# A change to a kernel

A Trainium2 kernel in raw Bass. Each change is traced through the code before it is run; then its result is given, and at the end why.

## The inputs

From the reference program:

~~~python
D_MODEL = 1024
BATCH = 1
SEQ = 1024
DEPTH = 1
DEC_BATCH = 8
DEC_SEQ = 4
PAST_LEN = 8192
PAGE_SIZE = 128
CONV_WIDTH = D_MODEL
CONV_K = 3
GDN_HEADS = 8
GDN_DK = 128
GDN_DV = 128
GDN_CONV_K = 4
GDN_CHUNK = 64
GDN_QK = GDN_HEADS * GDN_DK
GDN_V = GDN_HEADS * GDN_DV
GDN_CONV_CH = 2 * GDN_QK + GDN_V
MEM_TOKENS = 256
MEM_HEADS = 4
MEM_HEAD_DIM = D_MODEL // MEM_HEADS
MEM_Q = MEM_HEADS * MEM_HEAD_DIM
PEER_HEADS = 8
PEER_N_KEYS = 128
PEER_N_EXPERTS = PEER_N_KEYS * PEER_N_KEYS
PEER_D_KEY = 256
PEER_D_HALF = PEER_D_KEY // 2
PEER_TOPK = 16
PEER_BLOCK = 256
N_BRANCHES = 3
EPS = 1e-6
SPLITS = (CONV_WIDTH, CONV_WIDTH, CONV_WIDTH,
          GDN_QK, GDN_QK, GDN_V, GDN_V, GDN_HEADS, GDN_HEADS,
          MEM_Q, N_BRANCHES * D_MODEL)
IN_COLS = 3 * CONV_WIDTH + 2 * GDN_QK + 2 * GDN_V + 2 * GDN_HEADS + MEM_Q + N_BRANCHES * D_MODEL
kernel_name = 'hybrid_conv_gdn_mem_peer_step'
~~~

The reference program's inputs, by name, type and shape:

~~~text
x_prompt: float32 [1, 1024, 1024]
x_sample: float32 [8, 4, 1024]
mem_prompt: float32 [1, 256, 1024]
cache_mem_k: float32 [1, 8, 256, 4, 256]
cache_mem_v: float32 [1, 8, 256, 4, 256]
state_conv: float32 [1, 8, 2, 1024]
state_gdn_conv: float32 [1, 8, 3, 3072]
state_gdn: float32 [1, 8, 8, 128, 128]
norm_mix_g: float32 [1, 1024]
w_in: float32 [1, 1024, 11280]
conv_w: float32 [1, 3, 1024]
gdn_conv_w: float32 [1, 4, 3072]
gdn_a_log: float32 [1, 8]
gdn_dt_bias: float32 [1, 8]
gdn_norm_g: float32 [1, 128]
mem_norm_g: float32 [1, 1024]
w_mem_kv: float32 [1, 1024, 2048]
w_br_conv: float32 [1, 1024, 1024]
w_br_gdn: float32 [1, 1024, 1024]
w_br_mem: float32 [1, 1024, 1024]
w_out: float32 [1, 1024, 1024]
norm_ffn_g: float32 [1, 1024]
peer_w_q: float32 [1, 1024, 2048]
peer_sub_keys: float32 [1, 2, 8, 128, 128]
peer_u: float32 [1, 16384, 1024]
peer_v: float32 [1, 16384, 1024]
final_norm_g: float32 [1024]
~~~

## The kernel

This version passes the check below. Parts that the changes do not touch are left out, as marked.

~~~python
from contextlib import ExitStack
import concourse.bass as bass
from concourse import mybir
P = 128
F32 = mybir.dt.float32
F32R = mybir.dt.float32r
I32 = mybir.dt.int32
U32 = mybir.dt.uint32
ALU = mybir.AluOpType
ACT = mybir.ActivationFunctionType
X = mybir.AxisListType.X
ds = bass.ds
D = 1024
KT = D // P
# ... lines 15 to 17 left out
N = TP + NS
NCH = 3
CH = N // NCH
NT = 9
# ... lines 22 to 26 left out
TOPK = 16
# ... lines 28 to 35 left out
MIX, FFN, FINAL, MEM = range(4)
# ... lines 37 to 40 left out
def chunk(c):
    return slice(c * CH, (c + 1) * CH)
# ... lines 43 to 46 left out
        ps = ctx.enter_context(nc.psum_tensor("ps_const", [P, 2, 512], F32))
# ... lines 48 to 112 left out
def turn_rows(nc, k, rows_dram, xT, n_tiles, name, save=None):
    total = rows_dram.shape[0]
    with ExitStack() as ctx:
        rows = ctx.enter_context(nc.sbuf_tensor(name + "_rows", [P, 2, D], F32))
        ps = ctx.enter_context(nc.psum_tensor(name + "_ps", [P, 2, 2, 512], F32))
        landed = [nc.alloc_semaphore(f"{name}_landed{s}") for s in range(2)]
# ... lines 119 to 152 left out
def norm_channels(nc, k, xT, gain, width, name, high=None, low=None, out=None, wt=None, first_tiles=()):
# ... lines 154 to 156 left out
        sq = ctx.enter_context(nc.sbuf_tensor(name + "_sq", [P, 2, width], F32))
        root = ctx.enter_context(nc.sbuf_tensor(name + "_root", [P, width], F32))
        rinv = ctx.enter_context(nc.sbuf_tensor(name + "_rinv", [P, width], F32))
        full = out if out is not None else ctx.enter_context(nc.sbuf_tensor(name + "_full", [P, 2, width], F32))
        ps = ctx.enter_context(nc.psum_tensor(name + "_ps", [P, nch, 512], F32))
        squared = nc.alloc_semaphore(name + "_squared")
        summed = nc.alloc_semaphore(name + "_summed")
        rooted = nc.alloc_semaphore(name + "_rooted")
        inverted = nc.alloc_semaphore(name + "_inverted")
        normed = nc.alloc_semaphore(name + "_normed")
        high_made = nc.alloc_semaphore(name + "_high")
        low_made = nc.alloc_semaphore(name + "_low")
# ... lines 169 to 219 left out
        def sem(n):
            return nc.alloc_semaphore(f"{name}_{n}")
# ... lines 222 to 225 left out
        self.landed = [sem("landed0"), sem("landed1")]
        self.high_made = sem("high_made")
        self.low_made = sem("low_made")
        self.product_done = sem("product_done")
        self.passed = sem("passed")
    def allocate(self, nc, ctx, name):
        self.raw = ctx.enter_context(nc.sbuf_tensor(name + "_raw", [P, 2, KT, P], F32))
        self.high = [ctx.enter_context(nc.sbuf_tensor(f"{name}_high{s}", [P, KT, P], F32R)) for s in range(2)]
        self.low = [ctx.enter_context(nc.sbuf_tensor(f"{name}_low{s}", [P, KT, P], F32R)) for s in range(2)]
def load_weights(sp, wt, dram, column, w, s, first=False):
    if not first:
        sp.wait_ge(wt.low_made, w - 1)
    sp.dma_start(wt.raw[:, s, :, :], dram[:, ds(column, P)].rearrange("(k p) c -> p k c", p=P)).then_inc(wt.landed[s], 16)
def pass_waits(eng, passed):
    eng.sem_inc(passed, 1)
def cut_weights(pool, wt, s, turn, w, first=False):
    pool.wait_ge(wt.landed[s], 16 * turn + 16)
    if not first:
        pool.wait_ge(wt.product_done, w - 1)
        pass_waits(pool, wt.passed)
    pool.tensor_copy(wt.high[s][:, :, :], wt.raw[:, s, :, :]).then_inc(wt.high_made, 1)
    pool.wait_ge(wt.high_made, w + 1)
    pool.tensor_tensor(wt.low[s][:, :, :], wt.raw[:, s, :, :], wt.high[s][:, :, :].bitcast(F32),
                       ALU.subtract).then_inc(wt.low_made, 1)
def multiply(pe, wt, high, low, banks, s, rows=P, cut=None):
    for n in range(NCH):
        for kk in range(KT):
            if cut and n == 0:
                pe.wait_ge(cut[0], cut[1] + kk + 1)
            for a, b in ((wt.high[s], high), (wt.high[s], low), (wt.low[s], high)):
                last = pe.matmul(banks[0:rows, n, 0:CH], a[:, kk, 0:rows], b[:, kk, chunk(n)],
                                 start=(kk == 0 and a is wt.high[s] and b is high),
                                 stop=(kk == KT - 1 and a is wt.low[s]))
        if n == NCH - 1:
            last.then_inc(wt.product_done, 1)
class Steps:
    def __init__(self, eng, sem, base=0):
        self.eng, self.sem, self.base, self.n = eng, sem, base, 0
# ... lines 264 to 275 left out
    for name, tiles, _ in RUNS:
# ... lines 277 to 281 left out
        def sb(name, shape, dt=F32):
            return ctx.enter_context(nc.sbuf_tensor(name, shape, dt))
        def sem(name):
            return nc.alloc_semaphore(name)
        ps = ctx.enter_context(nc.psum_tensor("p_in", [P, 2, 4, 512], F32))
# ... lines 287 to 522 left out
        def sem(name):
            return nc.alloc_semaphore(name)
# ... lines 525 to 527 left out
        ps = ctx.enter_context(nc.psum_tensor("kv_ps", [P, 4, 512], F32))
        landed = [sem(f"kv_landed{s}") for s in range(4)]
        product_done, kept, turned, rows_kept, out_done = (sem("kv_" + n) for n in ("product", "kept", "turned", "rows", "out"))
# ... lines 531 to 581 left out
        def sb(name, shape, dt=F32):
            return ctx.enter_context(nc.sbuf_tensor(name, shape, dt))
        def sem(name):
            return nc.alloc_semaphore("ap_" + name)
        q = sb("ap_q", [P, 2, KT, P])
        probs = sb("ap_probs", [P, 2, MH, M])
        top, bias, total, inv = (sb("ap_" + n, [P, 2, MH]) for n in ("top", "bias", "total", "inv"))
# ... lines 589 to 593 left out
        landed = [sem("landed0"), sem("landed1")]
        stored = [sem("stored0"), sem("stored1")]
        scored, topped, biased, raised, own, normed, turned, kept, summed, out_kept = (
            sem(n) for n in ("scored", "topped", "biased", "raised", "own", "normed", "turned", "kept", "summed", "out_kept"))
# ... lines 598 to 708 left out
        def sb(name, shape, dt=F32):
            return ctx.enter_context(nc.sbuf_tensor(name, shape, dt))
        def sem(name):
            return nc.alloc_semaphore("as_" + name)
# ... lines 713 to 716 left out
        top, bias, total, inv = (sb("as_" + n, [P, 1]) for n in ("top", "bias", "total", "inv"))
# ... lines 718 to 722 left out
        q_in, zeroed, padded, turned, kept, kept_act, scored, summed, out_kept, stored = (
            sem(n) for n in ("q_in", "zeroed", "padded", "turned", "kept", "kept_act", "scored", "summed", "out_kept", "stored"))
# ... lines 725 to 817 left out
def decay_sums(nc, k):
    with ExitStack() as ctx:
        def sem(name):
            return nc.alloc_semaphore("sums_" + name)
        ps = ctx.enter_context(nc.psum_tensor("sums_ps", [P, 3, NT * H], F32))
        summed, masked, done = sem("summed"), sem("masked"), sem("done")
# ... lines 824 to 850 left out
def delta_prompt(nc, k, io, tmp, S_seq, S_seq_in):
    chunks = TP // P
    NL = len(LEVELS)
    with ExitStack() as ctx:
        def sb(name, dt=F32):
            return [ctx.enter_context(nc.sbuf_tensor(f"dp_{name}{g}", [P, HG, P], dt)) for g in range(2)]
        def sem(name):
            return nc.alloc_semaphore("dp_" + name)
        qkv = ctx.enter_context(nc.sbuf_tensor("dp_qkv", [P, 2, 3, H, P], F32))
# ... lines 860 to 870 left out
        banks = ctx.enter_context(nc.psum_tensor("dp_ps", [P, 2, 4, HG, P], F32))
        landed = [sem("landed0"), sem("landed1")]
# ... lines 873 to 899 left out
            def store(i, s):
                t = 2 * i + s
                for g in range(2):
                    sp.wait_ge(m["y_ready"], 2 * t + g + 1)
                    sp.dma_start(tmp["yb"][:, g * HG:(g + 1) * HG, ds(t * P, P)], y[:, g, :, :]).then_inc(stored[g], 16)
# ... lines 905 to 1026 left out
        def _(act):
            def B(g, b):
                return banks[:, g, b, :, :]
            def square(i, s):
                act.wait_ge(landed[s], 32 * i + 32)
                for g in range(2):
                    act.activation(sq_q[g][:, :, :], q_of(g, s), ACT.Square)
                    act.activation(sq_k[g][:, :, :], k_of(g, s), ACT.Square).then_inc(m["squared"], 1)
            def root(n, g, summed, rooted, out):
# ... lines 1036 to 1097 left out
                    own.did(pool.tensor_tensor(weight[g][:, :, :], over_heads(k["after"][:, :]), over_columns(beta), ALU.mult))
# ... lines 1099 to 1118 left out
        def _(dve):
# ... lines 1120 to 1150 left out
            def chunk_turn(i, s, kind=None):
# ... lines 1152 to 1172 left out
                for lv in range(1, NL):
                    for g in range(2):
                        n = 2 * t + g
                        dve.wait_ge(m["grown"], level_at(t, lv - 1, g, NL - 1))
                        if lv < NL - 1:
                            at = blocks_of(inv[g], lv, 0)
                            dve.tensor_tensor(at, at, packed(B(g, 0), lv), ALU.subtract)
                        at = blocks_of(invT[g], lv, 1)
# ... lines 1181 to 1225 left out
def delta_samples(nc, k, io, tmp, S, S_in):
    levels = [s for s in LEVELS if s < TS]
    last_tile = NT - 1
    with ExitStack() as ctx:
        def sb(name, shape, dt=F32):
            return ctx.enter_context(nc.sbuf_tensor("ds_" + name, shape, dt))
        def sem(name):
            return nc.alloc_semaphore("ds_" + name)
        qkv = sb("qkv", [P, 3, H, NS])
        z = sb("z", [P, H, NS])
        upto, after = sb("upto", [NS, NS]), sb("after", [NS, NS])
        sq, root, rinv = sb("sq", [P, 2, H, NS]), sb("root", [P, 2, H, NS]), sb("rinv", [P, 2, H, NS])
# ... lines 1238 to 1253 left out
        ps = ctx.enter_context(nc.psum_tensor("ds_ps", [P, 8, 512], F32))
        landed, made, did_pe, did_act, stored, S_step = (
            sem(n) for n in ("landed", "dve_step", "pe_step", "act_step", "stored", "S_step"))
# ... lines 1257 to 1260 left out
        def cols(b, rows=P, n=NS):
            return ps[0:rows, b, 0:H * n].rearrange("p (h n) -> p h n", n=n)
        def wide(b, rows=NS):
# ... lines 1264 to 1290 left out
        def _(dve):
            own = Steps(dve, made)
            own.did(dve.tensor_tensor(upto[:, :], k["upto"][0:NS, 0:NS], k["same_seq"][:, :], ALU.mult))
            own.did(dve.tensor_tensor(after[:, :], k["after"][0:NS, 0:NS], k["same_seq"][:, :], ALU.mult))
# ... lines 1295 to 1349 left out
            for h in range(H):
# ... lines 1351 to 1355 left out
                for half in range(2):
                    bs = slice(half * NB // 2, (half + 1) * NB // 2)
                    src = ps[:, 2 * (h % 2) + half, :].rearrange("p (b e) -> p b e", e=P)
                    dve.tensor_tensor(S[:, bs, h, :], S[:, bs, h, :], src, ALU.add).then_inc(S_step, 1)
        @block.scalar
        def _(act):
            act.wait_ge(landed, 32)
            act.activation(sq[:, :, :, :], qkv[:, 0:2, :, :], ACT.Square).then_inc(did_act, 1)
            act.wait_ge(did_pe, 1)
            act.activation(root[:, :, :, :], ps[:, 0, :].rearrange("p (a h n) -> p a h n", a=2, h=H), ACT.Sqrt, bias=k["eps"][:, 0:1]).then_inc(did_act, 1)
# ... lines 1366 to 1371 left out
            act.copy(o_raw[:, :, :], ps[NS:2 * NS, 4:6, :].rearrange("p b (h n) -> p (b h) n", n=P)).then_inc(o_copied, 1)
# ... lines 1373 to 1377 left out
            act.activation(o_root[:, :], o_ss[:, :], ACT.Sqrt, bias=k["eps"][0:NS, 0:1], scale=1.0 / P).then_inc(did_act, 1)
        @block.tensor
        def _(pe):
# ... lines 1381 to 1397 left out
            own.did(pe.matmul(ps[:, 6, 0:NB * H], k["ones"][0:NS, :], g_seq[:, :, :], start=True, stop=True))
# ... lines 1399 to 1419 left out
                                     wq[:, h, b, :, :].rearrange("p a n -> p (a n)"), S[:, b, h, :],
                                     start=(b == 0), stop=(b == NB - 1))
            own.did(last)
            pe.wait_ge(made, 16)
            own.did(heads(wide(2), attnT, v_new))
            pe.wait_ge(made, 20)
            own.did(turn(cols(6), o, NS))
            for h in range(H):
                pe.wait_ge(v_masked, h + 1)
                if h >= 2:
                    pe.wait_ge(S_step, 2 * (h - 2) + 2)
                for half in range(2):
# ... lines 1432 to 1439 stand in the diff
        def sem(name):
            return nc.alloc_semaphore("mb_" + name)
        ps = ctx.enter_context(nc.psum_tensor("mb_ps", [P, 2, 4, 512], F32))
# ... lines 1443 to 1506 stand in the diff
                with act.Fori(1 if st == 0 else 0, KT // 2) as i:
                    for s in range(2):
# ... lines 1509 to 1544 stand in the diff
STASHED = ROUTE_TILES + SPREAD_TILES
TOP_A, TOP_B = 4, 4
assert (TOP_A + 1) * (TOP_B + 1) > TOPK
WIDE = TOP_A * TOPK
PAIRS = WIDE + (TOPK - TOP_A) * TOP_B
class Acts:
    def __init__(self, nc, ctx):
        def sb(name, shape, dt=F32):
            return ctx.enter_context(nc.sbuf_tensor("ea_" + name, shape, dt))
        def sem(name):
            return nc.alloc_semaphore("ea_" + name)
        self.u_raw = sb("u_raw", [P, 2, D])
# ... lines 1557 to 1560 left out
        self.banks = ctx.enter_context(nc.psum_tensor("ea_banks", [P, NCH, 512], F32))
# ... lines 1562 to 1565 left out
def load_u(eng, acts, io, e, s):
    eng.dma_start(acts.u_raw[:, s, :], io["peer_u"][ds(e * P, P), :]).then_inc(acts.u_in[s], 16)
def turn_u(pe, k, acts, half, s, first=False):
# ... lines 1569 to 1573 left out
        last = pe.transpose(acts.ps_t[:, c // 4, c % 4, :], acts.u_raw[:, s, c * P:(c + 1) * P], k["ident"][:, :])
    last.then_inc(acts.u_turned, 1)
def act_chunk(pe, acts, high, low, e, s, n, q):
# ... lines 1577 to 1585 left out
def raise_u(act, acts, io, e, s, before, more=True):
# ... lines 1587 to 1592 left out
        last = act.copy(acts.uT_high[s][:, 4 * b:4 * b + 4, :], acts.ps_t[:, b, :, :])
    last.then_inc(acts.uT_high_made, 1)
def gelu_chunk(act, acts, tmp, half, s, n, q, first=False):
# ... lines 1596 to 1598 left out
    act.activation(acts.coef[:, s, chunk(n)], acts.banks[:, n, 0:CH], ACT.Gelu).then_inc(acts.chunk_kept, 1)
    if n == NCH - 1:
        act.wait_ge(acts.chunk_kept, q + 1)
        act.dma_start(tmp["acts"][ds(2 * half + s, 1), :, :].rearrange("o p n -> p (o n)"), acts.coef[:, s, :]).then_inc(acts.stored[s], 16)
# ... lines 1603 to 1605 left out
        last = dve.tensor_tensor(acts.uT_low[s][:, 4 * b:4 * b + 4, :], acts.ps_t[:, b, :, :],
                                 acts.uT_high[s][:, 4 * b:4 * b + 4, :].bitcast(F32), ALU.subtract)
# ... lines 1608 to 1610 left out
def top_experts(nc, k, io, tmp, high, low, room, picks, wt, acts):
# ... lines 1612 to 1614 left out
    with ExitStack() as ctx:
        def sb(name, shape, dt=F32):
            return ctx.enter_context(nc.sbuf_tensor("tk_" + name, shape, dt))
        def sem(name):
            return nc.alloc_semaphore("tk_" + name)
        ps = ctx.enter_context(nc.psum_tensor("tk_ps", [P, 3, 512], F32))
# ... lines 1621 to 1626 left out
        rows = free[:, 3 * NT * P:6 * NT * P].rearrange("q (t n c) -> q t n c", t=NT, n=3)
        cand = free[:, 6 * NT * P:6 * NT * P + NT * PAIRS].rearrange("q (t c) -> q t c", t=NT)
        top = [sb(f"top{s}", [P, NT, TOPK]) for s in range(2)]
        at = [sb(f"at{s}", [P, NT, TOPK], U32) for s in range(2)]
# ... lines 1631 to 1664 left out
        def cut_queries(pool, i, u):
            w = 2 * i + u
            pool.wait_ge(wt.landed[u], 16 * i + 16)
            pool.wait_ge(acts.chunk_done, 12 * i + 6 * u - 9)
            pass_waits(pool, wt.passed)
            pool.tensor_copy(wt.high[u][:, :, :], wt.raw[:, u, :, :]).then_inc(wt.high_made, 1)
            pool.wait_ge(wt.high_made, w + 1)
            pool.tensor_tensor(wt.low[u][:, :, :], wt.raw[:, u, :, :], wt.high[u][:, :, :].bitcast(F32),
                               ALU.subtract).then_inc(wt.low_made, 1)
# ... lines 1674 to 1928 left out
GATE_BLOCK = 48
def spread_gates(nc, k, io, tmp, high, low, room, picks, wt, acts):
    UN = 4
    BT = GATE_BLOCK
    blocks = N // BT
    units = 2 * BT // UN
    per_tile = units // 4
    SLOTS = 3
    with ExitStack() as ctx:
        def sb(name, shape, dt=F32):
            return ctx.enter_context(nc.sbuf_tensor("sg_" + name, shape, dt))
        def sem(name):
            return nc.alloc_semaphore("sg_" + name)
# ... lines 1942 to 1948 left out
        ps = ctx.enter_context(nc.psum_tensor("sg_ps", [P, SLOTS, UN, P], F32))
        cut, now_made, hot_made, spread, kept = (sem(n) for n in ("cut", "now_made", "hot_made", "spread", "kept"))
# ... lines 1951 to 1987 left out
            def unit(i, r, first=False):
                s = r % SLOTS
                pe.wait_ge(hot_made, units * i + r + 1)
                if not (first and r < SLOTS):
                    pe.wait_ge(kept, units * i + r - (SLOTS - 1))
                for u in range(UN):
                    pe.matmul(ps[:, s, u, :], second_key[s][:, u, :], first_high[s][:, u, :], start=True, stop=False)
                    last = pe.matmul(ps[:, s, u, :], second_key[s][:, u, :], first_low[s][:, u, :], start=False, stop=True)
                last.then_inc(spread, 1)
# ... lines 1997 to 2041 left out
def stashed_values(nc, io, tmp, yT):
    groups = STASHED // 2
    units = KT * NCH
    BANKS = 8
    with ExitStack() as ctx:
        def sb(name, shape, dt=F32):
            return ctx.enter_context(nc.sbuf_tensor("sv_" + name, shape, dt))
        def sem(name):
            return nc.alloc_semaphore("sv_" + name)
        v_raw = sb("v_raw", [P, 2, 2, D])
        coef = sb("coef", [P, 2, 2, N])
        gate = sb("gate", [P, 2, N // GATE_BLOCK, 2, GATE_BLOCK])
# ... lines 2054 to 2080 left out
        def _(pool):
            def turn(i, a):
# ... lines 2083 to 2085 left out
                for s in range(2):
                    at = coef[:, a, s, :].rearrange("p (b n) -> p b n", n=GATE_BLOCK)
# ... lines 2088 to 2133 left out
        def _(dve):
            def cut(i, a):
                g = 2 * i + a
                for s in range(2):
                    dve.wait_ge(c_high_made, 2 * g + s + 1)
                    dve.tensor_tensor(c_low[a][s][:, :], coef[:, a, s, :], c_high[a][s][:, :].bitcast(F32), ALU.subtract).then_inc(c_low_made, 1)
            def sum_up(i, a):
                g = 2 * i + a
                for q in range(units):
                    c, n = q // NCH, q % NCH
                    dve.wait_ge(multiplied, g * units + q + 1)
                    at = yT[:, c, chunk(n)]
# ... lines 2146 to 2155 left out
def experts(nc, k, io, tmp, h_high, h_low, yT):
    tiles = NE // P - STASHED
    groups = tiles // 2
    with ExitStack() as ctx:
        def sb(name, shape, dt=F32):
            return ctx.enter_context(nc.sbuf_tensor("ex_" + name, shape, dt))
        def sem(name):
            return nc.alloc_semaphore("ex_" + name)
# ... lines 2164 to 2168 left out
        gate = sb("gate", [P, 2, N])
# ... lines 2170 to 2178 left out
        units = KT * NCH
# ... lines 2180 to 2303 left out
        def _(dve):
# ... lines 2305 to 2311 left out
            def weigh(g, a, s):
                e = 2 * g + s
                dve.wait_ge(m["gelu_done"], e + 1)
                dve.wait_ge(g_in[s], 16 * g + 16)
                dve.tensor_tensor(coef[:, :], coef[:, :], gate[:, s, :], ALU.mult).then_inc(m["weighted"], 1)
                dve.wait_ge(m["weighted"], e + 1)
                dve.tensor_copy(c_high[a][s][:, :], coef[:, :]).then_inc(m["coef_high"], 1)
                dve.wait_ge(m["coef_high"], e + 1)
                dve.tensor_tensor(c_low[a][s][:, :], coef[:, :], c_high[a][s][:, :].bitcast(F32), ALU.subtract).then_inc(m["coef_low"], 1)
# ... lines 2321 to 2324 left out
            def sum_up(g):
                for c in range(KT):
                    for n in range(NCH):
                        dve.wait_ge(m["multiplied"], g * units + c * NCH + n + 1)
                        at = yT[:, c, chunk(n)]
# ... lines 2330 to 2352 left out
def norm_rows_out(nc, k, yT, gain_dram, dram):
    with ExitStack() as ctx:
        def sb(name, shape):
            return ctx.enter_context(nc.sbuf_tensor("ro_" + name, shape, F32))
        def sem(name):
            return nc.alloc_semaphore("ro_" + name)
        SLOTS = 3
        gain = sb("gain", [P, D])
        sq = sb("sq", [P, 3, N])
        total = sb("total", [1, NT * P])
        root, rinv = sb("root", [P, NT]), sb("rinv", [P, NT])
        rows = sb("rows", [P, SLOTS, D])
# ... lines 2365 to 2367 left out
        gain_in, squared, summed, row_kept, in_columns, rooted, inverted, turned, scaled = (
            sem(n) for n in ("gain_in", "squared", "summed", "row_kept", "in_columns", "rooted", "inverted", "turned", "scaled"))
# ... lines 2370 to 2373 left out
        def _(pe):
# ... lines 2375 to 2381 left out
            for c in range(KT):
                pe.wait_ge(squared, c + 1)
# ... lines 2384 to 2386 left out
                last.then_inc(summed, 1)
            turn(0)
            pe.wait_ge(row_kept, 1 + NCH)
# ... lines 2390 to 2395 left out
        def _(act):
            for c in range(KT):
                if c >= 3:
                    act.wait_ge(summed, c - 2)
                act.activation(sq[:, c % 3, :], yT[:, c, :], ACT.Square).then_inc(squared, 1)
            act.wait_ge(in_columns, 1)
            act.activation(root[:, :], sums[:, :], ACT.Sqrt, bias=k["eps"][:, 0:1], scale=1.0 / D).then_inc(rooted, 1)
        @block.vector
        def _(dve):
            dve.memset(total[:, N:NT * P], 0.0).then_inc(row_kept, 1)
            dve.wait_ge(summed, KT)
            for n in range(NCH):
                dve.tensor_copy(total[:, chunk(n)], row_sums[0:1, n, 0:CH]).then_inc(row_kept, 1)
            dve.wait_ge(rooted, 1)
            dve.reciprocal(rinv[:, :], root[:, :]).then_inc(inverted, 1)
            dve.wait_ge(inverted, 1)
# ... lines 2412 to 2421 left out
        def _(sp):
            sp.dma_start(gain[:, :], gain_dram.rearrange("o d -> (o d)").partition_broadcast(P)).then_inc(gain_in, 16)
            for t in range(NT):
                sp.wait_ge(scaled, t + 1)
                sp.dma_start(dram[t * P:t * P + size[t], :], rows[0:size[t], t % SLOTS, :]).then_inc(stored[t % SLOTS], 16)
            for s in range(SLOTS):
                sp.wait_ge(stored[s], 16 * len(range(s, NT, SLOTS)))
SHAPES = dict(
# ... lines 2430 to 2433 left out
    w_br_conv=(D, D), w_br_gdn=(D, D), w_br_mem=(D, D), w_out=(D, D), norm_ffn_g=(1, D),
    peer_w_q=(D, 2 * D), peer_sub_keys=(2, H, P, P), peer_u=(NE, D), peer_v=(NE, D), final_norm_g=(1, D))
# ... lines 2436 to 2439 left out
def build(nc, io):
    tmp = {name: nc.dram_tensor("tmp_" + name, shape, F32, kind="Internal").ap()
           for name, shape in dict(
               xT=(P, KT, N), ya=(P, KT, N), qkv=(P, 3 * KT, N), z=(P, KT, N), mq=(P, KT, N), gate=(P, 3 * KT, N),
               ym=(P, KT, N), yb=(P, KT, N), x2T=(P, KT, N), gates=(N // GATE_BLOCK, P, P, GATE_BLOCK),
               acts=(STASHED, P, N)).items()}
    with ExitStack() as ctx:
        def sb(name, shape, dt=F32):
            return ctx.enter_context(nc.sbuf_tensor(name, shape, dt))
# ... lines 2449 to 2453 left out
        def gain(n):
            return k["chan_a"][:, :, A_GAIN + n:A_GAIN + n + 1]
        with nc.cleanup_on_exit(), ExitStack() as part:
            k["chan_g"] = part.enter_context(nc.sbuf_tensor("chan_g", [P, 3 * KT, 32], F32))
            make_constants(nc, k, io)
            high = part.enter_context(nc.sbuf_tensor("h_high", [P, KT, N], F32R))
            low = part.enter_context(nc.sbuf_tensor("h_low", [P, KT, N], F32R))
            wt = Weights(nc, part, "w_in")
            with nc.sbuf_tensor("xT", [P, KT, N], F32) as xT:
                turn_rows(nc, k, io["x"], xT, NT, "x", save=tmp["xT"])
                norm_channels(nc, k, xT, gain(MIX), N, "mix", high=high, low=low, wt=wt,
                              first_tiles=[(io["w_in"], run_column("conv", 0, u)) for u in range(2)])
            project_in(nc, k, io, tmp, high, low, wt)
        with nc.cleanup_on_exit(), ExitStack() as part:
            memT, memn, kT = (part.enter_context(nc.sbuf_tensor(n, [P, KT, M], F32)) for n in ("memT", "memn", "kT"))
            v_rows = part.enter_context(nc.sbuf_tensor("v_rows", [P, MT, D], F32))
            turn_rows(nc, k, io["mem"], memT, MT, "mem")
            norm_channels(nc, k, memT, gain(MEM), M, "memn", out=memn)
            memory_kv(nc, k, io, memn, kT, v_rows)
            cache = part.enter_context(nc.sbuf_tensor("cache", [P, NB, MT, D], F32))
            cache_in = [nc.alloc_semaphore(f"cache_in{b}") for b in range(NB)]
            attend_prompt(nc, k, io, tmp, kT, v_rows, cache, cache_in)
            attend_samples(nc, k, io, tmp, cache, cache_in)
        with nc.cleanup_on_exit(), ExitStack() as part:
            for name, shape in (("decays", [P, 3, NT, H]), ("beta_decay", [P, NT, H]), ("level", [P, len(LEVELS), P])):
                k[name] = part.enter_context(nc.sbuf_tensor(name, shape, F32))
            S_seq = part.enter_context(nc.sbuf_tensor("S_seq", [P, NB, H, P], F32))
            decay_sums(nc, k)
            S_seq_in = nc.alloc_semaphore("S_seq_in")
            delta_prompt(nc, k, io, tmp, S_seq, S_seq_in)
            delta_samples(nc, k, io, tmp, S_seq, S_seq_in)
        with nc.cleanup_on_exit(), nc.sbuf_tensor("yT", [P, KT, N], F32) as yT:
            with ExitStack() as part:
# ... lines 2487 to 2498 stand in the diff
                with nc.cleanup_on_exit():
                    experts(nc, k, io, tmp, high, low, yT)
            with nc.cleanup_on_exit():
                stashed_values(nc, io, tmp, yT)
            norm_rows_out(nc, k, yT, io["final_norm_g"], io["out_y"])
def kernel(**inputs):
    import numpy as _np
    import concourse.bacc as _bacc
    from concourse.bass_utils import run_bass_kernel_spmd as _run
    nc = _bacc.Bacc("TRN2", target_bir_lowering=False, num_devices=1)
    tokens = [_np.reshape(inputs[name], (-1, D)) for name in ("x_prompt", "x_sample")]
# ... lines 2510 to 2518 left out
    return (r["out_y"][:TP].reshape(1, TP, D), r["out_y"][TP:].reshape(NB, TS, D),
            r["out_mem_k"].reshape(1, 1, M, MH, D // MH), r["out_mem_v"].reshape(1, 1, M, MH, D // MH),
            r["out_conv_p"].reshape(1, 1, CK - 1, D), r["out_gconv_p"].reshape(1, 1, GK - 1, 3 * D),
            r["out_gdn_p"].reshape(1, 1, H, P, P), r["out_conv_s"].reshape(1, NB, CK - 1, D),
            r["out_gconv_s"].reshape(1, NB, GK - 1, 3 * D), r["out_gdn_s"].reshape(1, NB, H, P, P))
~~~

## The check

Each version is built for the chip and then run in the instruction-level simulator with its race detector on. The run must end, and the outputs must be finite and agree with the reference within bounds. A version can fail by a data race, a semaphore race, a deadlock, NaN or inf, wrong values, a read of memory that it has not written, or a refusal by the build. The simulator fills memory that was never written with NaN and refuses most reads of bytes that still belong to an earlier tile.

## Change 1, to the kernel above

~~~diff
--- before.py
+++ after.py
@@ -1432,8 +1432,23 @@
                     bs = slice(half * NB // 2, (half + 1) * NB // 2)
                     last = pe.matmul(ps[:, 2 * (h % 2) + half, :], k_out[:, h, :], v_seq[:, h % 2, bs, :], start=True, stop=True)
                 last.then_inc(grow_done, 1)
-def merge_branches(nc, k, io, tmp, x2T, high, low, wt):
-    stages = (("ya", "w_br_conv"), ("yb", "w_br_gdn"), ("ym", "w_br_mem"), (None, "w_out"))
+def multiply_by_rows(pe, wt, high, low, banks, s, cut=None, row_done=None):
+    for kk in range(KT):
+        if cut:
+            pe.wait_ge(cut[0], cut[1] + kk + 1)
+        for n in range(NCH):
+            for a, b in ((wt.high[s], high), (wt.high[s], low), (wt.low[s], high)):
+                last = pe.matmul(banks[:, n, 0:CH], a[:, kk, :], b[:, kk, chunk(n)],
+                                 start=(kk == 0 and a is wt.high[s] and b is high),
+                                 stop=(kk == KT - 1 and a is wt.low[s]))
+        if kk == KT - 1:
+            last.then_inc(wt.product_done, 1)
+        elif row_done:
+            last.then_inc(row_done, 1)
+def merge_branches(nc, k, io, tmp, x2T, high, low, wt, wt_next, gain):
+    stages = (("ya", "w_br_conv"), ("yb", "w_br_gdn"), ("ym", "w_br_mem"))
+    W0 = 3 * KT
+    units = NCH * KT
     with ExitStack() as ctx:
         def sb(name, shape, dt=F32):
             return ctx.enter_context(nc.sbuf_tensor("mb_" + name, shape, dt))
@@ -1443,64 +1458,153 @@
         raw = sb("raw", [P, KT, N])
         gate = sb("gate", [P, 2, N])
         part = sb("part", [P, 2, N])
+        w_high = wt.high + [sb("w_high", [P, KT, P], F32R)]
+        w_low = wt.low + [sb("w_low", [P, KT, P], F32R)]
         merged = x2T
+        root, rinv = gate[:, 0, chunk(0)], gate[:, 0, chunk(1)]
+        sq = [gate[:, 1, chunk(n)] for n in range(NCH)]
+        full = [part[:, j // NCH, chunk(j % NCH)] for j in range(2 * NCH)]
+        first_in = [sem(f"first_in{kk}") for kk in range(KT)]
         raw_in = sem("raw_in")
         gate_in = [sem("gate_in0"), sem("gate_in1")]
-        high_made, low_made, gated, merged_done = sem("high_made"), sem("low_made"), sem("gated"), sem("merged_done")
-        x2_out = sem("x2_out")
+        high_made, low_made, row_done, gated, merged_done, last_merged = (
+            sem(n) for n in ("high_made", "low_made", "row_done", "gated", "merged_done", "last_merged"))
+        weighed, w_raised = sem("weighed"), sem("w_raised")
+        squared, summed, rooted, inverted, normed, h_high_made, h_low_made, x2_out = (
+            sem(n) for n in ("squared", "summed", "rooted", "inverted", "normed", "h_high_made", "h_low_made", "x2_out"))
         block = ctx.enter_context(nc.Block())
+        def unit(u):
+            return u // KT, u % KT, W0 + u
         @block.sync
         def _(sp):
-            sp.dma_start(raw[:, :, :], tmp["ya"]).then_inc(raw_in, 16)
+            def next_raw(st, c):
+                sp.wait_ge(low_made, KT * st + c + 1)
+                src = tmp[stages[st + 1][0]] if st < 2 else tmp["xT"]
+                sp.dma_start(raw[:, ds(c, 1), :], src[:, ds(c, 1), :]).then_inc(raw_in, 16)
+            for u in range(2):
+                load_weights(sp, wt, io[stages[0][1]], u * P, u, u, first=True)
+            for kk in range(KT):
+                sp.dma_start(raw[:, kk, :], tmp["ya"][:, kk, :]).then_inc(first_in[kk], 16)
             for st, (_, name) in enumerate(stages):
                 if st == 0:
-                    for u in range(2):
-                        load_weights(sp, wt, io[name], u * P, u, u, first=True)
+                    for c in range(2):
+                        next_raw(0, c)
                 with sp.Fori(1 if st == 0 else 0, KT // 2) as i:
                     for u in range(2):
                         load_weights(sp, wt, io[name], (2 * i + u) * P, st * KT + 2 * i + u, u)
-                if st < 3:
-                    sp.wait_ge(low_made, KT * (st + 1))
-                    sp.dma_start(raw[:, :, :], tmp[stages[st + 1][0]] if st < 2 else tmp["xT"]).then_inc(raw_in, 16)
-            sp.wait_ge(gated, 4 * KT)
-            sp.dma_start(tmp["x2T"], x2T[:, :, :]).then_inc(x2_out, 16)
-            sp.wait_ge(x2_out, 16)
+                        next_raw(st, 2 * i + u)
+            def store(n):
+                sp.wait_ge(gated, W0 + KT * (n + 1))
+                sp.dma_start(tmp["x2T"][:, :, chunk(n)], x2T[:, :, chunk(n)]).then_inc(x2_out, 16)
+            for u in range(units):
+                n, c, w = unit(u)
+                load_weights(sp, wt, io["w_out"], c * P, w, u % 2)
+                if n and c == KT - 1:
+                    store(n - 1)
+            for u in range(2):
+                sp.wait_ge(wt.low_made, W0 + units - 1 + u)
+                load_weights(sp, wt_next, io["peer_w_q"], u * P, u, u, first=True)
+            store(NCH - 1)
+            sp.wait_ge(x2_out, 16 * NCH)
         @block.gpsimd
         def _(pool):
             for u in range(2):
                 cut_weights(pool, wt, u, 0, u, first=True)
-            with pool.Fori(1, 4 * KT // 2) as i:
+            with pool.Fori(1, W0 // 2 + 1) as i:
                 for u in range(2):
                     cut_weights(pool, wt, u, i, 2 * i + u)
+            for u in range(2, units):
+                _, _, w = unit(u)
+                pool.wait_ge(w_raised, u - 1)
+                pool.tensor_tensor(w_low[u % 3][:, :, :], wt.raw[:, u % 2, :, :], w_high[u % 3][:, :, :].bitcast(F32),
+                                   ALU.subtract).then_inc(wt.low_made, 1)
+            for u in range(2):
+                pool.wait_ge(wt.product_done, W0 + units - 2 + u)
+                cut_weights(pool, wt_next, u, 0, u, first=True)
         @block.tensor
         def _(pe):
-            for st in range(4):
+            def branch(st):
                 for s in range(2):
                     w = st * KT + s
                     pe.wait_ge(wt.low_made, w + 1)
                     if st:
                         pe.wait_ge(gated, w - 1)
-                    multiply(pe, wt, high, low, ps[:, s, :, :], s, cut=(low_made, KT * st) if s == 0 else None)
-                with pe.Fori(1, KT // 2) as i:
+                    if s == 0:
+                        multiply_by_rows(pe, wt, high, low, ps[:, s, :, :], s, cut=(low_made, KT * st))
+                    else:
+                        multiply(pe, wt, high, low, ps[:, s, :, :], s)
+                with pe.Fori(1, KT // 2 - 1) as i:
                     for s in range(2):
                         w = st * KT + 2 * i + s
                         pe.wait_ge(wt.low_made, w + 1)
                         pe.wait_ge(gated, w - 1)
                         multiply(pe, wt, high, low, ps[:, s, :, :], s)
+                for s in range(2):
+                    w = st * KT + KT - 2 + s
+                    pe.wait_ge(wt.low_made, w + 1)
+                    pe.wait_ge(gated, w - 1)
+                    if s:
+                        multiply_by_rows(pe, wt, high, low, ps[:, s, :, :], s, row_done=row_done)
+                    else:
+                        multiply(pe, wt, high, low, ps[:, s, :, :], s)
+            def rows(u, kks, cut=False):
+                n, c, w = unit(u)
+                for kk in kks:
+                    if cut:
+                        pe.wait_ge(low_made, W0 + kk + 1)
+                    for a, b in ((w_high[u % 3], high), (w_high[u % 3], low), (w_low[u % 3], high)):
+                        last = pe.matmul(ps[:, u % 2, n, 0:CH], a[:, kk, :], b[:, kk, chunk(n)],
+                                         start=(kk == 0 and a is w_high[u % 3] and b is high),
+                                         stop=(kk == KT - 1 and a is w_low[u % 3]))
+                if KT - 1 in kks:
+                    last.then_inc(wt.product_done, 1)
+            def add_squares(u):
+                n, c, w = unit(u)
+                pe.wait_ge(squared, u + 1)
+                if c == 0 and n >= 2:
+                    pe.wait_ge(rooted, n - 1)
+                pe.matmul(ps[:, n % 2, 3, 0:CH], k["ones"][:, :], sq[u % 3], start=(c == 0), stop=(c == KT - 1)).then_inc(summed, 1)
+            for st in range(3):
+                branch(st)
+            for u in range(2):
+                pe.wait_ge(wt.low_made, W0 + u + 1)
+                pe.wait_ge(gated, W0 + u - 1)
+                rows(u, range(KT - 1), cut=True)
+            for u in range(2):
+                rows(u, [KT - 1], cut=True)
+            for u in range(2, units):
+                n, c, w = unit(u)
+                pe.wait_ge(wt.low_made, w + 1)
+                pe.wait_ge(gated, w - 1)
+                if c == 0:
+                    pe.wait_ge(low_made, W0 + KT + n)
+                rows(u, range(KT))
+                add_squares(u - 2)
+            for u in range(units - 2, units):
+                add_squares(u)
         @block.scalar
         def _(act):
-            for st in range(4):
-                for c in range(KT):
-                    if c == 0:
-                        if st < 3:
-                            act.wait_ge(raw_in, 16 * (st + 1))
+            def cut(st):
+                for kk in range(KT):
+                    if st == 0:
+                        act.wait_ge(first_in[kk], 16)
+                    else:
+                        act.wait_ge(raw_in, 16 * KT * st)
+                        if kk < KT - 1:
+                            act.wait_ge(row_done, (KT - 1) * (st - 1) + kk + 1)
                         else:
-                            act.wait_ge(merged_done, 2 * KT)
-                        if st:
-                            act.wait_ge(wt.product_done, st * KT)
-                    act.copy(high[:, c, :], raw[:, c, :] if st < 3 else merged[:, c, :]).then_inc(high_made, 1)
-                if st == 3:
-                    break
+                            act.wait_ge(wt.product_done, KT * st)
+                    act.copy(high[:, kk, :], raw[:, kk, :]).then_inc(high_made, 1)
+            def cut_merged():
+                for kk in range(KT - 1):
+                    act.wait_ge(row_done, 2 * (KT - 1) + kk + 1)
+                    act.wait_ge(merged_done, KT + kk + 1)
+                    act.copy(high[:, kk, :], merged[:, kk, :]).then_inc(high_made, 1)
+                act.wait_ge(wt.product_done, W0)
+                for n in range(NCH):
+                    act.wait_ge(last_merged, n + 1)
+                    act.copy(high[:, KT - 1, chunk(n)], merged[:, KT - 1, chunk(n)]).then_inc(high_made, 1)
+            def load_gates(st):
                 if st == 0:
                     for s in range(2):
                         act.dma_start(gate[:, s, :], tmp["gate"][:, s, :]).then_inc(gate_in[s], 16)
@@ -1509,36 +1613,124 @@
                         w = st * KT + 2 * i + s
                         act.wait_ge(gated, w - 1)
                         act.dma_start(gate[:, s:s + 1, :], tmp["gate"][:, ds(w, 1), :]).then_inc(gate_in[s], 16)
+            def raise_weights(u):
+                _, _, w = unit(u)
+                act.wait_ge(wt.landed[u % 2], 16 * (w // 2) + 16)
+                act.wait_ge(wt.product_done, w - 2)
+                act.copy(w_high[u % 3][:, :, :], wt.raw[:, u % 2, :, :]).then_inc(w_raised, 1)
+            def square(u):
+                n, c, w = unit(u)
+                act.wait_ge(gated, w + 1)
+                if u >= 3:
+                    act.wait_ge(summed, u - 2)
+                act.activation(sq[u % 3], x2T[:, c, chunk(n)], ACT.Square).then_inc(squared, 1)
+            def find_root(n):
+                act.wait_ge(summed, KT * (n + 1))
+                if n:
+                    act.wait_ge(inverted, n)
+                act.activation(root, ps[:, n % 2, 3, 0:CH], ACT.Sqrt, bias=k["eps"][:, 0:1], scale=1.0 / D).then_inc(rooted, 1)
+            def raise_h(n, cs):
+                for c in cs:
+                    act.wait_ge(normed, KT * n + c + 1)
+                    act.copy(high[:, c, chunk(n)], full[c % 6]).then_inc(h_high_made, 1)
+            for st in range(3):
+                cut(st)
+                load_gates(st)
+            cut_merged()
+            raise_weights(2)
+            for u in range(units):
+                n, c, w = unit(u)
+                if 1 <= u < units - 2:
+                    raise_weights(u + 2)
+                if n and c == 2:
+                    find_root(n - 1)
+                square(u)
+                if n and 3 <= c < 7:
+                    raise_h(n - 1, (2 * c - 6, 2 * c - 5))
+            find_root(NCH - 1)
+            raise_h(NCH - 1, range(KT))
         @block.vector
         def _(dve):
-            for st in range(4):
-                for c in range(KT):
-                    dve.wait_ge(high_made, st * KT + c + 1)
-                    src = raw[:, c, :] if st < 3 else merged[:, c, :]
-                    dve.tensor_tensor(low[:, c, :], src, high[:, c, :].bitcast(F32), ALU.subtract).then_inc(low_made, 1)
-                if st == 3:
-                    dve.wait_ge(raw_in, 64)
-                    dve.wait_ge(low_made, 4 * KT)
-                with dve.Fori(0, KT // 2) as i:
+            def cut(st, kks):
+                for kk in kks:
+                    dve.wait_ge(high_made, st * KT + kk + 1)
+                    src = raw[:, kk, :] if st < 3 else merged[:, kk, :]
+                    dve.tensor_tensor(low[:, kk, :], src, high[:, kk, :].bitcast(F32), ALU.subtract).then_inc(low_made, 1)
+            def weigh(st, i, s):
+                c = 2 * i + s
+                w = st * KT + c
+                dve.wait_ge(wt.product_done, w + 1)
+                dve.wait_ge(gate_in[s], 16 * (st * (KT // 2)) + 16 * i + 16)
+                for n in range(NCH):
+                    at = merged[:, ds(c, 1), chunk(n)].rearrange("p o n -> p (o n)") if st == 0 else part[:, s, chunk(n)]
+                    last = dve.tensor_tensor(at, ps[:, s, n, 0:CH], gate[:, s, chunk(n)], ALU.mult)
+                last.then_inc(gated, 1)
+                if st:
+                    dve.wait_ge(gated, w + 1)
+                    dve.tensor_tensor(merged[:, ds(c, 1), :], merged[:, ds(c, 1), :], part[:, s:s + 1, :], ALU.add).then_inc(merged_done, 1)
+            def weigh_last():
+                w = W0 - 1
+                dve.wait_ge(wt.product_done, w + 1)
+                dve.wait_ge(gate_in[1], 16 * (W0 // 2))
+                for n in range(NCH):
+                    dve.tensor_tensor(part[:, 1, chunk(n)], ps[:, 1, n, 0:CH], gate[:, 1, chunk(n)], ALU.mult).then_inc(weighed, 1)
+                    dve.wait_ge(weighed, n + 1)
+                    at = merged[:, KT - 1, chunk(n)]
+                    dve.tensor_tensor(at, at, part[:, 1, chunk(n)], ALU.add).then_inc(last_merged, 1)
+                dve.wait_ge(weighed, NCH)
+                dve.sem_inc(gated, 1)
+            def invert(n):
+                dve.wait_ge(rooted, n + 1)
+                if n:
+                    dve.wait_ge(normed, KT * n)
+                dve.reciprocal(rinv, root).then_inc(inverted, 1)
+                dve.wait_ge(inverted, n + 1)
+            def scale(n, cs):
+                for c in cs:
+                    j = KT * n + c
+                    if j >= 6:
+                        dve.wait_ge(h_low_made, KT * n + c - 5 if c >= 6 else KT * n)
+                    dve.scalar_tensor_tensor(out=full[c % 6], in0=x2T[:, c, chunk(n)], scalar=gain[:, c, :], in1=rinv,
+                                             op0=ALU.mult, op1=ALU.mult).then_inc(normed, 1)
+            def cut_h(n, cs):
+                for c in cs:
+                    dve.wait_ge(h_high_made, KT * n + c + 1)
+                    dve.tensor_tensor(low[:, c, chunk(n)], full[c % 6], high[:, c, chunk(n)].bitcast(F32), ALU.subtract).then_inc(h_low_made, 1)
+            cut(0, range(KT))
+            for st in range(3):
+                with dve.Fori(0, KT // 2 - 1) as i:
                     for s in range(2):
-                        c = 2 * i + s
-                        w = st * KT + c
-                        dve.wait_ge(wt.product_done, w + 1)
-                        if st < 3:
-                            dve.wait_ge(gate_in[s], 16 * (st * (KT // 2)) + 16 * i + 16)
-                        for n in range(NCH):
-                            at = merged[:, ds(c, 1), chunk(n)].rearrange("p o n -> p (o n)")
-                            if st == 0:
-                                last = dve.tensor_tensor(at, ps[:, s, n, 0:CH], gate[:, s, chunk(n)], ALU.mult)
-                            elif st < 3:
-                                last = dve.tensor_tensor(part[:, s, chunk(n)], ps[:, s, n, 0:CH], gate[:, s, chunk(n)], ALU.mult)
-                            else:
-                                x_at = raw[:, ds(c, 1), chunk(n)].rearrange("p o n -> p (o n)")
-                                last = dve.tensor_tensor(at, ps[:, s, n, 0:CH], x_at, ALU.add)
-                        last.then_inc(gated, 1)
-                        if st in (1, 2):
-                            dve.wait_ge(gated, w + 1)
-                            dve.tensor_tensor(merged[:, ds(c, 1), :], merged[:, ds(c, 1), :], part[:, s:s + 1, :], ALU.add).then_inc(merged_done, 1)
+                        weigh(st, i, s)
+                weigh(st, KT // 2 - 1, 0)
+                if st < 2:
+                    cut(st + 1, range(KT))
+                    weigh(st, KT // 2 - 1, 1)
+                else:
+                    cut(3, range(KT - 1))
+                    weigh_last()
+            for n in range(NCH):
+                dve.wait_ge(high_made, W0 + KT + n)
+                c = KT - 1
+                dve.tensor_tensor(low[:, c, chunk(n)], merged[:, c, chunk(n)], high[:, c, chunk(n)].bitcast(F32), ALU.subtract).then_inc(low_made, 1)
+            dve.wait_ge(raw_in, 16 * KT * 3)
+            dve.wait_ge(low_made, W0 + KT + 2)
+            for u in range(units):
+                n, c, w = unit(u)
+                dve.wait_ge(wt.product_done, w + 1)
+                dve.tensor_tensor(x2T[:, c, chunk(n)], ps[:, u % 2, n, 0:CH], raw[:, c, chunk(n)], ALU.add).then_inc(gated, 1)
+                if n:
+                    if c == 2:
+                        invert(n - 1)
+                    if 4 <= c:
+                        cut_h(n - 1, (2 * c - 8, 2 * c - 7))
+                    if 3 <= c < 7:
+                        scale(n - 1, (2 * c - 6, 2 * c - 5))
+            n = NCH - 1
+            invert(n)
+            scale(n, range(6))
+            cut_h(n, range(2))
+            scale(n, range(6, KT))
+            cut_h(n, range(2, KT))
 LOWEST = -3.4028234663852886e38
 ROUTE_TILES = 2 * H + 4
 SPREAD_TILES = 44
@@ -2487,12 +2679,10 @@
                 high = part.enter_context(nc.sbuf_tensor("h2_high", [P, KT, N], F32R))
                 low = part.enter_context(nc.sbuf_tensor("h2_low", [P, KT, N], F32R))
                 with nc.cleanup_on_exit(), ExitStack() as streams:
-                    picks = streams.enter_context(nc.sbuf_tensor("picks", [P, 2 * NT * TOPK * TOPK], F32))
                     wt_merge = Weights(nc, streams, "w_mb")
                     wt_keys = Weights(nc, streams, "w_tk", slots_of=wt_merge)
-                    merge_branches(nc, k, io, tmp, yT, high, low, wt_merge)
-                    norm_channels(nc, k, yT, gain(FFN), N, "ffn", high=high, low=low, wt=wt_keys,
-                                  first_tiles=[(io["peer_w_q"], u * P) for u in range(2)])
+                    merge_branches(nc, k, io, tmp, yT, high, low, wt_merge, wt_keys, gain(FFN))
+                    picks = streams.enter_context(nc.sbuf_tensor("picks", [P, 2 * NT * TOPK * TOPK], F32))
                     acts = Acts(nc, streams)
                     top_experts(nc, k, io, tmp, high, low, yT, picks, wt_keys, acts)
                     spread_gates(nc, k, io, tmp, high, low, yT, picks, wt_merge, acts)
~~~

### Trace

Step 1. The hunks in order.
- Hunk 1 adds `multiply_by_rows` (kk outside n, signalling `row_done`) and cuts `stages` to three. `W0 = 24`, `units = 24`.
- Hunk 2 adds third slots `w_high[2]` and `w_low[2]`, views `root`, `rinv`, `sq` on `gate`, `full` on `part`, and many semaphores. It rewrites the SP, Pool and PE streams: `raw` arrives by row, `w_out` runs as 24 (n, c) units, and squares accumulate in `ps[:, n % 2, 3]`.
- Hunk 3 adds weight raising, squares, roots and `raise_h` on the Scalar engine. The Vector engine gains `weigh_last`, `invert`, `scale` and `cut_h`.
- Hunk 4 moves `picks` after the merge, drops `norm_channels` for FFN, and passes `wt_keys` and `gain(FFN)`.

Step 2. `raw` by row. Can a reload hit a row still being read? `next_raw(st, c)` waits `low_made` >= 8st+c+1. That Vector subtraction followed the Scalar copy through `high_made`, so both readers of row c are finished. `raw_in` gets 8×16 = 128 per stage and is waited only at 128, 256 and 384. Eight DMAs share it, but only full totals are waited, and stage st+1 rows are issued only after `cut(st)` has passed its own wait. Stage 0 has one semaphore per row. The DMA page's warning about partial counts on a shared semaphore is therefore respected.

Step 3. Overwriting `high` and `low` while the last product of a stage runs. For stage 1 row kk, `cut` waits `row_done` >= kk+1, given by w=7 after all three n of that row. Stage 2 starts at 8 and stage 3 at 15, seven per stage. Row 7 waits `product_done` 8, 16 or 24. Matmuls complete in program order, as the Trainium skill's TensorE page states, so earlier products have also finished reading. `low[:, kk]` follows through `high_made`.

Step 4. Does the Vector order hang at a stage seam? It runs `weigh(st, 3, 0)` (product 8st+7), `cut(st+1)`, then `weigh(st, 3, 1)`. `cut` needs w=8st+7, for which PE needs `gated` >= 8st+6, already reached. The Scalar engine reaches `cut(st+1)` after `load_gates(st)`, whose largest wait is also `gated` 8st+6. PE starts w=8 with `gated` 7 and w=9 with `gated` 8, which comes after `cut(1)`. SP mixes weight loads with row loads: w=10 needs `wt.low_made` 9, hence product 7, and w=7 was loaded long before. No cycle appears.

Step 5. The seam into `w_out`. `cut_merged` needs `merged_done` 8+kk+1; for kk=6 that is 15, given by w=22 before `cut(3, range(7))`. `high_made` then stands at 31. Row 7 arrives by chunk, giving 32, 33 and 34, and the Vector engine waits `W0 + KT + n` = 32+n. PE's row 7 for units 0 and 1 waits `low_made` 32 (chunk 0); unit 8 waits 33 and unit 16 waits 34. `weigh_last` waits `weighed` before each add and raises `gated` to 24 only after `weighed` 3. Unit 1 needs exactly 24, since slot 1 held w=23. In-place `x2T` writes start after `low_made` 34, when all readers of `merged` are finished.

Step 6. Weight slots. Pool's `Fori(1, 13)` cuts w=2..25, so units 0 and 1 are in `wt.high[0]` and `[1]`. `raise_weights(2)` waits `landed[0]` 224 (16×13+16) and product 24. Unit 3 (w=27) waits product 25, so unit 0 has released slot 0. A middle unit, 12 (w=36), waits product 34; slot 0 was last used by unit 9 (w=33). Raises total 22; Pool's last wait is `w_raised` 22. Pool's write of `w_low[u % 3]` inherits the product wait. `raw` reloads wait `low_made` w-1, after both readers of w-2.

Step 7. The hand-over to `wt_next`. SP waits `wt.low_made` 47 and 48 before refilling raw slots 0 and 1, last holding w=46 and w=47. Pool waits product 46 and 47: slot 0 was last read by unit 21 (w=45), slot 1 by unit 22 (w=46), and unit 23 uses the third slot. The counts close. Lines of `top_experts`, `norm_channels` and `spread_gates` that might depend on semaphore totals or on `passed` are left out.

Step 8. PSUM. Unit u writes bank (u%2, n), and `gated` w-1 means unit u-2 is evacuated. While the Vector engine reads one u%2 half, PE writes the other. Squares use (n%2, 3), untouched by any product. The n=2 sum returns to bank (0,3) after `rooted` 1. `find_root(0)` reads (0,3) while PE may write (1,3), a different bank. Units 0 and 1 keep groups open in separate banks, so no `start` clears another group.

Step 9. Views on `gate` and `part`. `square(0)` waits `gated` 25, after `weigh_last` read `gate[:, 1]`; `gate[:, 0]` ended at w=22. `sq[u % 3]` is rewritten after `summed` u-2, so unit u-3's sum is complete. `root` is rewritten after `inverted` n. `full` has six slots: `scale` c=6 and c=7 wait `h_low_made` 8n+1 and 8n+2, which follow the Scalar copies of slots 0 and 1; c<6 with n>0 waits 8n. `part` was last read by earlier Vector adds, already followed by many completed waits.

Step 10. Does the norm pipeline stall? At unit 10, the Scalar engine raises unit 12 (product 34, units through 9), then `find_root(0)` waits `summed` 8; PE issues `add_squares(7)` after unit 9. Vector waits `rooted` 1 after writing unit 10. Unit 11: Vector scales 0,1 and Scalar raises them; unit 12: Vector cuts 0,1, then scales 2,3. At unit 15 it cuts 6,7, raised in unit 14. The tail scales 0..5, cuts 0,1, scales 6,7, then cuts the rest, matching `raise_h(2, range(8))`. SP's `store(0)` at u=15 waits `gated` 32, already behind unit 15. No hang.

Step 11. Is `high[:, c, chunk(n-1)]` still needed when `raise_h` writes it? Only units of n-1 read that chunk; all are evacuated before unit 8n+3's square. `low` is safe by the same product waits. The scaled operands start at partition 0; `gain[:, c, :]` is [P, 1]. Legal.

Step 12. Space and ends. The merge gains 8192 bytes of slots and loses `picks`, 18432 bytes. SP waits `x2_out` 48 at the end, so later reuse of `yT` follows the stores.

Step 13. No fault is met in the printed lines. The riskiest access is the Scalar overwrite of `high` rows under a running product, closed by `act.wait_ge(row_done, ...)`. The remaining risk lies in unseen users of `wt_merge` totals. The forecast is a pass.

Verdict before the run: it passes the check (chance of passing: 84 in 100).

### Result

The version passed the check.

## Why change 1 passed

A near version failed with a semaphore race:

~~~text
SemaphoreRace: Activation (I-10094) increments semaphore 102:w_mb_high_made from 26 to 27 and is not ordered after Pool (I-7764)'s wait for it >= 26, which can be met by Pool (I-7760) (incremented it to 26) and also by this update: on hardware the wait may pass after either.
~~~

From that version to this one:

~~~diff
--- before.py
+++ after.py
@@ -1470,5 +1470,5 @@
         high_made, low_made, row_done, gated, merged_done, last_merged = (
             sem(n) for n in ("high_made", "low_made", "row_done", "gated", "merged_done", "last_merged"))
-        weighed = sem("weighed")
+        weighed, w_raised = sem("weighed"), sem("w_raised")
         squared, summed, rooted, inverted, normed, h_high_made, h_low_made, x2_out = (
             sem(n) for n in ("squared", "summed", "rooted", "inverted", "normed", "h_high_made", "h_low_made", "x2_out"))
@@ -1516,5 +1516,5 @@
             for u in range(2, units):
                 _, _, w = unit(u)
-                pool.wait_ge(wt.high_made, w + 1)
+                pool.wait_ge(w_raised, u - 1)
                 pool.tensor_tensor(w_low[u % 3][:, :, :], wt.raw[:, u % 2, :, :], w_high[u % 3][:, :, :].bitcast(F32),
                                    ALU.subtract).then_inc(wt.low_made, 1)
@@ -1618,5 +1618,5 @@
                 act.wait_ge(wt.landed[u % 2], 16 * (w // 2) + 16)
                 act.wait_ge(wt.product_done, w - 2)
-                act.copy(w_high[u % 3][:, :, :], wt.raw[:, u % 2, :, :]).then_inc(wt.high_made, 1)
+                act.copy(w_high[u % 3][:, :, :], wt.raw[:, u % 2, :, :]).then_inc(w_raised, 1)
             def square(u):
                 n, c, w = unit(u)
~~~

The place most likely to break is the seam where raising `w_out` weights moves from Pool to the Scalar engine. Pool's `cut_weights` copies w=25, increments `wt.high_made` to 26, then waits `pool.wait_ge(wt.high_made, w + 1)`, which is 26.

In the near version `raise_weights(2)` (w=26) incremented that same semaphore. Its waits are `landed[0]` 224 and `product_done` 24. Pool's copy of w=25 also needs only product 24 and its own landing, so nothing orders the Scalar increment after Pool's wait or after Pool's own increment to 26. The message says so: Activation's update from 26 to 27 is not ordered after Pool I-7764's wait for >= 26, which Pool I-7760 or that update can meet. If the Scalar increment came first, Pool could subtract against an unfinished `wt.high[1]` (not run).

In this version `.then_inc(w_raised, 1)` and `pool.wait_ge(w_raised, u - 1)` keep the engines apart. `wt.high_made` has only Pool as incrementer here and ends at 26; `w_raised` has only the Scalar engine and runs 1 to 22, matching u=2..23.

The deciding rule, that a wait must not be meetable by an increment ordered neither after it nor after the increments it counts, lies behind the message.

On a chip. No chip run of this version is shown, and a pass in the simulator leaves that open.

The trace in hindsight. The forecast was right. Step 6 came nearest the deciding point: it recounted `w_raised` to 22 and the product waits that free slot 0, but never asked which engines increment each semaphore, so the separation of `w_raised` from `wt.high_made` went unremarked. Step 13 named the `row_done` overwrite as riskiest; that wait is real, yet the near version shows the seam between Pool and the Scalar engine was the fragile one. Step 7 left open the unseen users of `wt_merge` and `wt_next` totals; the pass settles that for the check.

To carry over. When a change moves part of a job to another engine, list every engine that increments each semaphore of that job; where the old and the new engine both increment one semaphore, check at the seam that, for every wait on it, by any engine, that does not count the new engine's increments, the new engine's first increment of it is ordered after that wait or after the increments that wait counts, or give the new engine a semaphore of its own.
